# A change to a kernel

A Trainium2 kernel in raw Bass. Each change is traced through the code before it is run; then its result is given, and at the end why.

## The inputs

From the reference program:

~~~python
D_MODEL = 2048
BATCH = 1
SEQ = 1024
DEPTH = 1
RET_HEADS = 4
RET_DK = 128
RET_DV = 256
RET_WIDTH = RET_HEADS * RET_DV
HG_HEADS = 8
HG_DK = 128
HG_DV = 128
HG_WIDTH = HG_HEADS * HG_DV
MIX_WIDTH = RET_WIDTH + HG_WIDTH
RET_CHUNK = 128
HG_CHUNK = 64
ROPE_BASE = 10000.0
EPS = 1e-6
ALPHA = (2.0 * DEPTH) ** 0.25
BETA = (8.0 * DEPTH) ** -0.25
RET_LOG2_DECAY = tuple(5.0 + 7.0 * h / (RET_HEADS - 1) for h in range(RET_HEADS))
SPLITS = (RET_HEADS * RET_DK, RET_HEADS * RET_DK, RET_WIDTH, RET_WIDTH,
          HG_HEADS * HG_DK, HG_HEADS * HG_DK, HG_WIDTH, HG_WIDTH)
IN_WIDTH = sum(SPLITS)
SPLIT_POINTS = [int(v) for v in np.cumsum(SPLITS)[:-1]]
kernel_name = "hymba_retnet_hgrn2_deepnorm_adaln"
_drawn_inputs = setup_inputs
def setup_inputs(seed: int = 0) -> dict:
    key = jax.random.key(seed)
    ks = jax.random.split(key, 12)
    f32 = jnp.float32
    x = jax.random.normal(ks[0], (BATCH, SEQ, D_MODEL), f32)
    c = jax.random.normal(ks[1], (BATCH, D_MODEL), f32)
    offset = jax.random.randint(ks[2], (BATCH, 1), 0, 1024, dtype=jnp.int32)
    positions = (offset + jnp.arange(SEQ, dtype=jnp.int32)[None, :]).astype(jnp.int32)
    w_ada = 0.5 * D_MODEL ** -0.5 * jax.random.normal(ks[3], (DEPTH, D_MODEL, 3 * D_MODEL), f32)
    b_ada = 0.01 * jax.random.normal(ks[4], (DEPTH, 3 * D_MODEL), f32)
    col_scale = jnp.asarray(np.concatenate([
        np.full(n, BETA if j in (2, 6) else 1.0, np.float32) for j, n in enumerate(SPLITS)]))
    w_in = D_MODEL ** -0.5 * jax.random.normal(ks[5], (DEPTH, D_MODEL, IN_WIDTH), f32) * col_scale
    lb_logits = 0.1 * jax.random.normal(ks[6], (DEPTH + 1, HG_HEADS * HG_DK), f32)
    hg_norm_w = 1.0 + 0.02 * jax.random.normal(ks[7], (DEPTH, HG_WIDTH), f32)
    w_out = BETA * MIX_WIDTH ** -0.5 * jax.random.normal(ks[8], (DEPTH, MIX_WIDTH, D_MODEL), f32)
    ln_w = 1.0 + 0.02 * jax.random.normal(ks[9], (DEPTH, D_MODEL), f32)
    ln_b = 0.02 * jax.random.normal(ks[10], (DEPTH, D_MODEL), f32)
    return {"x": x, "c": c, "positions": positions, "w_ada": w_ada, "b_ada": b_ada,
            "w_in": w_in, "lb_logits": lb_logits, "hg_norm_w": hg_norm_w, "w_out": w_out,
            "ln_w": ln_w, "ln_b": ln_b}
def setup_inputs(seed=0):
    import zlib
    import numpy as np
    out = dict(_drawn_inputs(seed))
    spreads = {}
    factors = {'b_ada': 8.0, 'lb_logits': 8.0, 'hg_norm_w': 8.0, 'ln_w': 2.787, 'ln_b': 2.86}
    for name, (base, spread) in spreads.items():
        noise = np.random.default_rng([zlib.crc32(name.encode()), seed]).standard_normal(out[name].shape)
        drawn = base * np.exp(spread * noise) if base else spread * noise
        out[name] = __import__('jax').numpy.asarray(drawn.astype(out[name].dtype))
    for name, factor in factors.items():
        out[name] = (out[name] * factor).astype(out[name].dtype)
    return out
~~~

## The kernel

This version passes the check below. Parts that the changes do not touch are left out, as marked.

~~~python
from contextlib import ExitStack
import numpy as np
import concourse.bass as bass
from concourse import mybir
ACT = mybir.ActivationFunctionType
ALU = mybir.AluOpType
F32 = mybir.dt.float32
F32R = mybir.dt.float32r
U8 = mybir.dt.uint8
I32 = mybir.dt.int32
ds = bass.ds
P = 128
T, D = 1024, 2048
NT, NK = T // P, D // P
# ... lines 15 to 22 left out
STEPS = 8
RING = 4
RET_PANELS = 3 * RET_HEADS
PANELS = RET_PANELS + 4 * PAIRS
# ... lines 27 to 52 left out
def hymba_layer(nc, x, c, positions, w_ada, b_ada, w_in, lb_logits, hg_norm_w, w_out, ln_w, ln_b, out):
# ... lines 54 to 56 left out
    mix_hi_dram = nc.dram_tensor("mixed_hi", (NK, P, T), F32, kind="Internal").ap()
    mix_lo_dram = nc.dram_tensor("mixed_lo", (NK, P, T), F32, kind="Internal").ap()
    gate_dram = nc.dram_tensor("gate_row", (1, D), F32, kind="Internal").ap()
    start = (nc.sbuf_base + 63) // 64 * 64
    def place(name, at, shape, dt=F32):
        size = (int(np.prod(shape[1:])) * (1 if dt == U8 else 4) + 31) // 32 * 32
        assert start + at + size <= nc.sbuf_usable_end, (name, start + at + size - nc.sbuf_usable_end)
        return nc.alloc_sbuf_tensor_at(name, list(shape), dt, offset=start + at), at + size
    KB = 1024
    h_hi, at = place("h_hi", 0, [P, NK, T], F32R)
    h_lo, at = place("h_lo", at, [P, NK, T], F32R)
    H_LO = 64 * KB
    x_in = [place(f"x_in{i}", i * 8 * KB, [P, D])[0] for i in range(XBUFS)]
    angle = place("angle", 48 * KB, [P, T])[0]
    turns = place("turns", 52 * KB, [P, T])[0]
    pos_i = place("pos_i", 56 * KB, [P, T], I32)[0]
    part_t = place("part_t", 56 * KB, [P, T])[0]
    smalls = place("smalls", 60 * KB, [P, P])[0]
    lnx_t = place("lnx_t", H_LO, [P, NK, T])[0]
    w_raw, _ = place("w_raw", at, [P, RING, 512])
    w_low, at = place("w_low", at, [P, RING, 512], F32R)
    w_high, at = place("w_high", at, [P, RING, 512], F32R)
    ident, at = place("ident", at, [P, P])
    ones, at = place("ones", at, [P, P])
    smalls_t, at = place("smalls_t", at, [P, 40])
    vecs, at = place("vecs", at, [P, 96])
    stats, at = place("stats", at, [P, 64])
# ... lines 84 to 88 left out
    one_t = ones[:, 0:1]
    half_pi = vecs[:, 81:82]
    freq_t, sign_t = vecs[:, 82:83], vecs[:, 83:84]
    k_decay, chunk_decay = vecs[:, 84:88], vecs[:, 88:92]
    ln_upper = vecs[:, 64:72]
    head_vecs = vecs[:, 92:96]
    at_buf, at = place("at_buf", at, [P, 2, P])
# ... lines 96 to 101 stand in the diff
    dec_t, at = place("dec_t", at, [P, 2, 2])
    ada_bias = tmp_e[:, 0:32]
    A0 = at
    r_q, at = place("r_q", A0, [P, T])
    r_k, at = place("r_k", at, [P, T])
    r_qx, at = place("r_qx", at, [P, T])
    r_t, at = place("r_t", at, [P, T])
    V0 = at
    r_v, at = place("r_v", at, [P, NT, RET_DV])
    r_g, at = place("r_g", at, [P, 2, T])
    r_o, at = place("r_o", at, [P, 2, T])
    cos_t, at = place("cos_t", at, [P, T])
    sin_t, at = place("sin_t", at, [P, T])
# ... lines 115 to 125 stand in the diff
    Z0 = at
    g_v, at = place("g_v", at, [P, NT, 256])
    g_g, at = place("g_g", at, [P, 2, T])
    g_o, at = place("g_o", at, [P, 2, T])
    lev, at = place("lev", at, [P, 2, NL + 1, 256])
    qe, at = place("qe", at, [P, 2, 256])
    gate_bc = place("gate_bc", A0, [P, D])[0]
    z, at = place("z", Z0, [P, 4, D])
    x_re, at = place("x_re", at, [P, 4, 512])
    late = place("late", 0, [P, NK, T])[0]
    lnw_bc, lnb_bc = late[:, 0:4, 0:512], late[:, 4:8, 0:512]
    main = nc.alloc_psum_tensor("main", [P, 4, 512], F32)
    sc0 = nc.alloc_psum_tensor("sc0", [P, 512], F32)
    sc1 = nc.alloc_psum_tensor("sc1", [P, 512], F32)
    ops = nc.alloc_psum_tensor("ops", [P, 512], F32)
    aux = nc.alloc_psum_tensor("aux", [P, 512], F32)
# ... lines 142 to 158 left out
    ada_used = sem("ada_used")
# ... lines 160 to 165 left out
    gate_used, gate_turned, gate_copied, gate_stored = (
        sem("gate_used"), sem("gate_turned"), sem("gate_copied"), sem("gate_stored"))
    w_loaded = [sem(f"w_loaded{i}") for i in range(RING)]
# ... lines 169 to 184 left out
    mix_in = [sem(f"mix_in{i}") for i in range(NK - 2)]
# ... lines 186 to 192 left out
    def in_step(panel, k):
        return panel * STEPS + (k + 1), k % RING, panel * 2 + (k // RING + 1)
    def out_step(blk, k):
        return blk * BSTEPS + (PANELS * STEPS + k + 1), k % RING, blk * 4 + (PANELS * 2 + k // RING + 1)
# ... lines 197 to 206 left out
    def hg_norm(n, half):
        return n * 2 + (2 * RET_HEADS + half)
    def ret_mix(r, half, e):
        return r * 4 + (2 * half + e)
    def hg_mix(n, half):
        return n * 2 + (4 * RET_HEADS + half)
# ... lines 213 to 219 stand in the diff
    x_t = x[0].rearrange("(t p) n -> p t n", p=P)
    out_t = out[0].rearrange("(t p) n -> p t n", p=P)
    @block.sync
    def _(sp):
        sp.dma_start(ident[:], table_dram[:, 0:P]).then_inc(tables_in, 16)
        sp.dma_start(vecs[:, 82:84], table_dram[:, 9 * P + 8:9 * P + 10]).then_inc(tables_in, 16)
        sp.dma_start(vecs[:, 84:92], table_dram[:, 9 * P:9 * P + 8]).then_inc(tables_in, 16)
        sp.dma_start(pos_i[:], positions.to_broadcast([P, T])).then_inc(pos_in, 16)
        sp.wait_ge(set_up, 1)
        sp.dma_start(smalls[0:16, :], lb_logits.rearrange("a (h p) -> (a h) p", p=P)).then_inc(smalls_in, 16)
        sp.dma_start(smalls[16:24, :], hg_norm_w.rearrange("a (h p) -> (a h) p", p=P)).then_inc(smalls_in, 16)
        sp.dma_start(smalls[24:40, :], c.rearrange("a (k p) -> (a k) p", p=P)).then_inc(smalls_in, 16)
# ... lines 232 to 238 stand in the diff
                sp.dma_start(ada_in[i % 4][:, :, 256 * h:256 * h + 256],
                             cols[:, :, h, 256 * j:256 * j + 256]).then_inc(ada_loaded[i % 4], 16)
        for t in range(NT):
            if t >= XBUFS:
                sp.wait_ge(x_turned, 4 * (t - XBUFS + 1))
            sp.dma_start(x_in[t % XBUFS][:], x_t[:, t, :]).then_inc(x_loaded[t % XBUFS], 16)
            if t >= XBUFS - 1:
                ada(t - XBUFS + 1)
        sp.dma_start(masks[:], masks_dram).then_inc(tables_in, 16)
        def slot_free(panel, k):
            if k >= RING:
                sp.wait_ge(w_used, panel * (STEPS - 1) + (k - RING + 1))
            elif k == RING - 1:
                sp.wait_ge(bank_done[3], panel)
            else:
                sp.wait_ge(w_used, panel * (STEPS - 1) + (k - RING + 2))
        def load_split(col, col2, kp):
            dst = w_raw[:, kp % RING, :].rearrange("p (k n) -> p k n", k=2)
            sp.dma_start(dst[:, :, 0:P], w_in_k[:, 2 * kp:2 * kp + 2, ds(col, P)]).then_inc(w_loaded[kp % RING], 16)
            sp.dma_start(dst[:, :, P:2 * P], w_in_k[:, 2 * kp:2 * kp + 2, ds(col2, P)]).then_inc(w_loaded[kp % RING], 16)
        def load_wide(col, kp):
            dst = w_raw[:, kp % RING, :].rearrange("p (k n) -> p k n", k=2)
            sp.dma_start(dst, w_in_k[:, 2 * kp:2 * kp + 2, ds(col, 2 * P)]).then_inc(w_loaded[kp % RING], 32)
        def panel_loads(panel, first, load):
            for kp in range(first, STEPS):
                slot_free(panel, kp)
                load(kp)
        def qk_load(r, kp):
# ... lines 267 to 284 stand in the diff
            panel_loads(3 * r, 0, lambda kp: qk_load(r, kp))
            panel_loads(3 * r + 1, 0, lambda kp: v_load(r, kp))
            panel_loads(3 * r + 2, 0, lambda kp: load_wide(C_RG + 256 * r, kp))
        def hg_loads(p, last_behind=None):
            base = 4 * p + RET_PANELS
            panel_loads(base, 0, lambda kp: load_split(C_HQ + 256 * p, C_HF + 256 * p, kp))
# ... lines 291 to 293 left out
        with sp.Fori(0, PAIRS) as p:
            hg_loads(p)
        def out_slot_free(blk, k):
            if k >= RING:
                sp.wait_ge(w_used, blk * (BSTEPS - 1) + (PANELS * (STEPS - 1) + k - RING + 1))
            elif k == RING - 1:
                sp.wait_ge(bank_done[3], blk + PANELS)
            else:
                sp.wait_ge(w_used, blk * (BSTEPS - 1) + (PANELS * (STEPS - 1) + k - RING + 2))
        def load_out(blk, nb, k):
            sp.dma_start(w_raw[:, k % RING, :], w_out_k[:, k, ds(nb * 512, 512)]).then_inc(w_loaded[k % RING], 32)
        def load_mixed(m):
            sp.dma_start(h_hi[:, m, :].bitcast(F32), mix_hi_dram[m]).then_inc(mix_in[m], 16)
            sp.dma_start(h_lo[:, m, :].bitcast(F32), mix_lo_dram[m]).then_inc(mix_in[m], 16)
        last = PANELS - 1
        sp.wait_ge(mix_stored, 32 * 28)
        for k in range(RING):
            out_slot_free(0, k)
            load_out(0, 0, k)
            for kp in (k,) if k < 3 else (3, 4, 5, 6, 7):
                if kp < STEPS - 1:
                    sp.wait_ge(w_used, last * (STEPS - 1) + kp + 1)
                else:
                    sp.wait_ge(bank_done[3], PANELS)
# ... lines 318 to 324 left out
        out_loads(0, 0, RING)
        with sp.Fori(1, 4) as nb:
            out_loads(nb, nb)
        with sp.Fori(0, 4) as nb:
            out_loads(nb + 4, nb)
        sp.wait_ge(out_stored, 16 * NT)
        sp.wait_ge(gate_stored, 16)
    @block.tensor
    def _(pe):
        def mm(*a, **k):
            return nc.tensor.matmul(*a, skip_group_check=True, **k)
        pe.wait_ge(tables_in, 48)
        pe.wait_ge(smalls_in, 64)
        nc.tensor.transpose(sc0[:, 0:P], smalls[:], ident[:]).then_inc(smalls_turned, 1)
        for t in range(NT):
            pe.wait_ge(x_normed, t + 1)
            for b in range(4):
                if t >= 1:
                    pe.wait_ge(x_placed, 4 * (t - 1) + b + 1)
                for j in range(4):
                    k = 4 * b + j
# ... lines 346 to 359 stand in the diff
        w_part, h_part = (w_high, w_low), (h_hi, h_lo)
        def panel(pj, turned, hooks, first=False):
            for kp in range(STEPS):
                count, slot, _ = in_step(pj, kp)
                pe.wait_ge(w_lo_ready, count)
                if first and kp < STEPS - 1:
# ... lines 366 to 368 left out
                for b in range(4):
                    if kp == 0 and first:
                        if b == 0:
                            pe.wait_ge(x_placed, 4 * NT)
                    elif kp == 0:
                        pe.wait_ge(bank_read[b], pj)
                    for kk in range(2):
                        k = 2 * kp + kk
                        if turned:
                            cc, half = b // 2, b % 2
                            for i, (wp, hp) in enumerate(parts):
                                last = mm(main[:, b, :], w_part[wp][:, slot, kk * 256 + cc * P:kk * 256 + (cc + 1) * P],
                                          h_part[hp][:, k, half * 512:(half + 1) * 512],
                                          start=(k == 0 and i == 0), stop=(k == NK - 1 and i == 2))
                        else:
                            for ti in range(2):
                                t = 2 * b + ti
                                for i, (hp, wp) in enumerate(parts):
                                    last = mm(main[:, b, ti * 256:(ti + 1) * 256], h_part[hp][:, k, t * P:(t + 1) * P],
                                              w_part[wp][:, slot, kk * 256:(kk + 1) * 256],
                                              start=(k == 0 and i == 0 and ti == 0), stop=(k == NK - 1 and i == 2))
                    if kp == STEPS - 1:
                        last.then_inc(bank_done[b], 1)
                    elif b == 3:
                        last.then_inc(w_used, 1)
                    for hook in hooks(kp, b):
                        hook()
# ... lines 396 to 401 stand in the diff
            mm(sc0[:, 0:P], r_k[:, cs], r_q[:, cs], start=True, stop=True).then_inc(scores_done, 1)
        def ret_kt(r, c):
            cs = slice(c * P, (c + 1) * P)
            if c < 7:
                if not (isinstance(r, int) and r == 0 and c == 0):
# ... lines 407 to 414 stand in the diff
                for b in range(4):
                    pe.wait_ge(bank_read[b], 3 * r + 2)
            pe.wait_ge(at_ready, ret_chunk(r, c + 1))
            if not (isinstance(r, int) and r == 0 and c == 0):
                pe.wait_ge(o_copied, ret_chunk(r, c))
            if c:
                pe.wait_ge(state_ready, ret_upd(r, c))
                pe.wait_ge(qx_ready, r + 1)
            for e in range(2):
                es = slice(e * P, (e + 1) * P)
                last = mm(ops[:, es], r_v[:, c, es], at_buf[:, c % 2, :], start=True, stop=(c == 0))
                if c:
                    last = mm(ops[:, es], state[:, es], r_qx[:, c * P:(c + 1) * P], start=False, stop=True)
            last.then_inc(pv_done, 1)
            if c < 7:
                pe.wait_ge(kt_copied, ret_upd(r, c + 1))
                mm(aux[:, P:P + RET_DV], kt_buf[:, c % 2, :], r_v[:, c, :], start=True, stop=True).then_inc(kv_done, 1)
        def ret_ssum(r, half):
# ... lines 433 to 437 left out
            for e in range(2):
                last = mm(aux[:, :], ones[:], r_t[:, e * 512:(e + 1) * 512], start=(e == 0), stop=(e == 1))
            last.then_inc(ssum_done, 1)
        def hg_score(n, side, c):
# ... lines 442 to 445 left out
            for i in range(NL):
                g = lev[:, u % 2, i, cc * P:(cc + 1) * P]
                bank, col = (sc0, i * P) if i < 4 else (sc1, (i - 4) * P)
                mm(bank[:, col:col + P], g, g, start=True, stop=True)
            cs = slice(c * P, (c + 1) * P)
            mm(sc1[:, 3 * P:4 * P], g_k[:, cs], g_q[:, cs], start=True, stop=True).then_inc(scores_done, 1)
# ... lines 452 to 458 left out
        def hg_apply(n, side, c):
# ... lines 460 to 463 left out
            last = mm(ops[:, 0:P], v, at_buf[:, c % 2, :], start=True, stop=(c == 0))
            if c:
                pe.wait_ge(state_ready, hg_upd(n, c))
                last = mm(ops[:, 0:P], state[:, 0:P], qe[:, u % 2, cc * P:(cc + 1) * P], start=False, stop=True)
            last.then_inc(pv_done, 1)
            if c < 7:
                pe.wait_ge(kt_copied, hg_upd(n, c + 1))
                mm(aux[:, P:2 * P], kt_buf[:, c % 2, :], v, start=True, stop=True).then_inc(kv_done, 1)
        def hg_ssum(n, half, upd):
# ... lines 473 to 475 left out
            mm(aux[:, :], ones[:], tmp_s[:], start=True, stop=True).then_inc(ssum_done, 1)
# ... lines 477 to 512 left out
            return hooks
        def ret_hooks_after(r):
            def hooks(kp, b):
                if b == 0 and kp == 0:
                    return (lambda: ret_apply(r, 7),)
                if b == 2 and kp in (1, 2):
                    return (lambda: ret_ssum(r, kp - 1),)
# ... lines 520 to 526 stand in the diff
                    pe.wait_ge(gate_used, 2 * NK)
                    for j, bank in enumerate((sc0, sc1, ops, aux)):
                        last = mm(bank[:, :], ones[:], gate_sum[:, j * 512:(j + 1) * 512], start=True, stop=True)
                    last.then_inc(gate_turned, 1)
                return (work,)
            return ()
        panel(0, True, next_mod, first=True)
# ... lines 534 to 539 left out
        def pair(p, before):
# ... lines 541 to 545 left out
        pair(0, ret_hooks_after(RET_HEADS - 1))
        with pe.Fori(1, PAIRS) as p:
            pair(p, hg_hooks(2 * p - 2, 2 * p - 1, 24, 8))
        def out_block(blk, half, hooks):
            for k in range(BSTEPS):
                count, slot, _ = out_step(blk, k)
                pe.wait_ge(w_lo_ready, count)
                if isinstance(blk, int) and blk == 0:
                    if k < NK - 2:
                        pe.wait_ge(mix_in[k], 32)
                    else:
                        pe.wait_ge(mlo_ready, LAST_MIX + (1, 3)[k - NK + 2])
                if isinstance(blk, int) and blk == 4 and k == 0:
                    pe.wait_ge(mlo_ready, LAST_MIX + 4)
                for b in range(4):
# ... lines 561 to 563 left out
                    for i, (hp, wp) in enumerate(parts):
                        last = mm(main[:, b, :], h_part[hp][:, k, t * P:(t + 1) * P], w_part[wp][:, slot, :],
                                  start=(k == 0 and i == 0), stop=(k == BSTEPS - 1 and i == 2))
                    if k == BSTEPS - 1:
                        last.then_inc(bank_done[b], 1)
                    elif b == 3:
                        last.then_inc(w_used, 1)
# ... lines 571 to 579 left out
    def _(act):
        fn = nc.scalar.activation
        nc.scalar.preload_act_table_set("natural_log_exp_and_others")
        act.wait_ge(smalls_turned, 1)
        fn(smalls_t[:], sc0[:, 0:40], ACT.Copy)
        fn(ada_bias, sc0[:, 40:72], ACT.Copy).then_inc(smalls_placed, 1)
        act.wait_ge(smalls_placed, 1)
        fn(cond, smalls_t[:, 24:40], ACT.Exp, scale=-1.0).then_inc(cond_exp, 1)
        act.wait_ge(lb_diff, 1)
# ... lines 589 to 595 stand in the diff
            act.drain()
            fn(v, v, ACT.Exp, scale=-0.5)
            act.drain()
            fn(m, m, ACT.Copy, scale=v)
            act.drain()
# ... lines 601 to 606 stand in the diff
                   main[:, b, :].rearrange("p (k n) -> p k n", k=4), ACT.Copy).then_inc(x_placed, 1)
        act.wait_ge(angle_ready, 1)
        fn(turns[:], angle[:], ACT.Abs)
        act.drain()
        fn(cos_t[:], turns[:], ACT.Sin, bias=half_pi, scale=-1.0)
        fn(sin_t[:], angle[:], ACT.Sin)
        act.drain()
        fn(sin_t[:], sin_t[:], ACT.Copy, scale=sign_t).then_inc(trig_ready, 1)
        nc.scalar.preload_act_table_set("natural_log_exp_and_others")
        def w_hi(step):
            count, slot, use = step
            act.wait_ge(w_loaded[slot], use * 32)
            fn(w_high[:, slot, :], w_raw[:, slot, :], ACT.Copy).then_inc(w_hi_ready, 1)
        def lead(pj, k):
            w_hi(in_step(pj, k + LEAD) if k + LEAD < STEPS else in_step(pj + 1, k + LEAD - STEPS))
# ... lines 622 to 627 stand in the diff
                    act.wait_ge(h_ready, k - 1)
                fn(h_tmp[:, k % 2, :], lnx_t[:, k, :], ACT.Identity, bias=shift_t[:, k:k + 1],
# ... lines 630 to 637 stand in the diff
                fn(dst, main[:, b, :], ACT.Copy).then_inc(bank_read[b], 1)
        def ret_read_qk(r, pj):
            if isinstance(r, int):
                act.wait_ge(h_ready, NK - 2)
                act.wait_ge(h_last, 2)
            else:
                act.wait_ge(pv_done, ret_chunk(r, 0))
# ... lines 645 to 651 stand in the diff
        def ret_read_g(r, pj):
            if not isinstance(r, int):
                act.wait_ge(mixed_ready, ret_mix(r, 0, 0))
            read_banks(pj, (r_g[:, 1, 0:512], r_g[:, 1, 512:T]), (2, 3))
        def copy_kt(update, c, scale):
            act.wait_ge(kt_done, update + 1)
            fn(kt_buf[:, c % 2, :], aux[:, 0:P], ACT.Copy, scale=scale).then_inc(kt_copied, 1)
        def ret_chunk_work(r, c_score, c_apply):
            if c_apply is not None:
                act.wait_ge(pv_done, ret_chunk(r, c_apply + 1))
                if c_apply == 0 and not isinstance(r, int):
# ... lines 663 to 681 left out
        def gate_sigmoid(mix, norm, gates):
            act.wait_ge(o_normed, norm)
            act.wait_ge(silu_done, mix) if not (isinstance(mix, int) and mix == 0) else None
            fn(tmp_e[:], gates, ACT.Exp, scale=-1.0)
            act.drain()
            fn(tmp_e[:], tmp_e[:], ACT.Ln, bias=one_t)
            act.drain()
            fn(tmp_e[:], tmp_e[:], ACT.Exp, scale=-1.0).then_inc(gate_ready, 1)
        def mixed_hi(mix, norm, o):
            act.wait_ge(mixed_ready, mix + 1)
            act.wait_ge(ssum_done, norm)
            if not (isinstance(mix, int) and mix == 0):
# ... lines 694 to 704 left out
        def rstd_guard(r, half):
            norm = ret_norm(r, half)
            act.wait_ge(ssum_done, norm + 1)
            if not (isinstance(r, int) and r == 0 and half == 0):
                act.wait_ge(o_normed, norm)
            if not (isinstance(r, int) and r == 0) and half == 0:
# ... lines 711 to 714 left out
        def ret_head(r, first):
            if first:
                pass
            else:
                for kp in range(STEPS):
# ... lines 720 to 725 left out
            for kp in range(STEPS):
# ... lines 727 to 729 left out
                if first and kp == 7:
                    act.wait_ge(gate_turned, 1)
                    for j, bank in enumerate((sc0, sc1, ops, aux)):
                        last = fn(gate_out[0:1, j * 512:(j + 1) * 512], bank[0:1, :], ACT.Copy)
                    last.then_inc(gate_copied, 1)
            for kp in range(STEPS):
                if kp == 0:
                    ret_read_v(r, 3 * r + 1)
                ret_chunk_work(r, kp, kp - 1 if kp else None)
                lead(3 * r + 2, kp)
        ret_head(0, True)
        with act.Fori(1, RET_HEADS) as r:
            nc.scalar.preload_act_table_set("natural_log_exp_and_others")
            ret_head(r, False)
        def hg_read_qf(n, pj, first=False):
            if first:
                act.wait_ge(mix_stored, 32 * 16)
                act.wait_ge(pv_done, 8 * RET_HEADS)
            else:
                act.wait_ge(lev_ready, n * 4)
# ... lines 750 to 755 left out
            act.drain()
            fn(g_b[:], g_b[:], ACT.Ln, bias=one_t)
            fn(g_k[:], g_k[:], ACT.Ln, bias=one_t)
        def hg_log(n):
            act.drain()
# ... lines 761 to 763 left out
            act.drain()
# ... lines 765 to 788 left out
        def hg_mix_work(n, side, half, norm, tail=False):
# ... lines 790 to 792 left out
            if tail:
                act.wait_ge(mixed_ready, mix + 1)
                act.wait_ge(bank_done[3], PANELS)
                fn(h_hi[:, NK - 2 + side, hs], g_o[:, side, hs], ACT.Copy).then_inc(mhi_ready, 1)
# ... lines 797 to 807 left out
        def pair(p, first):
            base = 4 * p + RET_PANELS
            for kp in range(STEPS):
# ... lines 811 to 826 left out
            for kp in range(STEPS):
# ... lines 828 to 831 left out
            for kp in range(STEPS):
# ... lines 833 to 837 left out
            for kp in range(STEPS):
# ... lines 839 to 845 left out
        pair(0, True)
        with act.Fori(1, PAIRS) as p:
            nc.scalar.preload_act_table_set("natural_log_exp_and_others")
            pair(p, False)
        def out_lead(blk, k, last=False):
            k2 = k + LEAD
            if k2 < BSTEPS:
                w_hi(out_step(blk, k2))
            elif not last:
                w_hi(out_step(blk + 1, k2 - BSTEPS))
# ... lines 856 to 865 left out
        def z_rstd(i):
# ... lines 867 to 869 left out
            act.drain()
# ... lines 871 to 883 left out
    def _(dve):
        tt, ts, stt = nc.vector.tensor_tensor, nc.vector.tensor_scalar, nc.vector.scalar_tensor_tensor
# ... lines 886 to 888 left out
        dve.drain()
        tt(lbtmp[:, 0:8], l0, lower, ALU.subtract)
        tt(lbtmp[:, 8:16], l1, lower, ALU.subtract)
        dve.drain()
        nc.vector.memset(half_pi, float(np.pi / 2)).then_inc(lb_diff, 1)
        dve.wait_ge(cond_exp, 1)
        ts(cond, cond, 1.0, None, ALU.add)
        dve.drain()
        nc.vector.reciprocal(cond, cond)
        dve.drain()
        tt(cond, cond, smalls_t[:, 24:40], ALU.mult).then_inc(cond_ready, 1)
        dve.wait_ge(lb_exp, 1)
        tt(lower, lbtmp[:, 0:8], lbtmp[:, 8:16], ALU.add)
        dve.drain()
        nc.vector.reciprocal(upper, lower)
        dve.drain()
        tt(lower, lbtmp[:, 0:8], upper, ALU.mult)
        dve.drain()
        ts(upper, lower, -1.0, 1.0, ALU.mult, ALU.add)
        dve.drain()
        ts(ln_upper, upper, 2.0 ** -60, None, ALU.max)
        ts(lower, lower, 2.0 ** -60, None, ALU.max).then_inc(lb_ready, 1)
# ... lines 911 to 927 stand in the diff
            for j in range(4):
                nc.vector.bn_stats(stats[:, 32 + 6 * j:38 + 6 * j], x_in[t % XBUFS][:, j * 512:(j + 1) * 512])
            dve.drain()
            nc.vector.bn_aggr(stats[:, 2 * t:2 * t + 2], stats[:, 32:56]).then_inc(x_stats, 1)
            if t >= XBUFS:
                ada_add(t - XBUFS)
        def w_lo(step):
            count, slot, _ = step
            dve.wait_ge(w_hi_ready, count)
            tt(w_low[:, slot, :], w_raw[:, slot, :], w_high[:, slot, :].bitcast(F32), ALU.subtract).then_inc(w_lo_ready, 1)
        def lead(pj, k):
            w_lo(in_step(pj, k + LEAD) if k + LEAD < STEPS else in_step(pj + 1, k + LEAD - STEPS))
        def start_step(k):
            return in_step(k // STEPS, k % STEPS)
        def mod_columns(j):
            dve.wait_ge(mod_done, j + 1)
            sums = (sc0, sc1)[j % 2]
            js = slice(2 * j, 2 * j + 2)
            tt(shift_t[:, js], sums[:, 0:2], ada_bias[:, js], ALU.add)
            stt(out=scale1_t[:, js], in0=sums[:, 2:4], scalar=1.0, in1=ada_bias[:, 16 + 2 * j:18 + 2 * j],
                op0=ALU.add, op1=ALU.add).then_inc(mod_ready, 1)
        for j in range(1, NK // 2):
            for i in range(4 * j, 4 * j + 4):
# ... lines 951 to 966 stand in the diff
            if i < 2:
                dve.wait_ge(gate_bias_in, 16)
            else:
# ... lines 970 to 975 stand in the diff
                nc.vector.tensor_copy(dst, main[:, b, :]).then_inc(bank_read[b], 1)
        def rope(x_, pj, banks):
            for b in banks:
                dve.wait_ge(bank_read[b], pj + 1)
            tt(r_t[0:64, :], x_[64:P, :], sin_t[64:P, :], ALU.mult)
            tt(r_t[64:P, :], x_[0:64, :], sin_t[0:64, :], ALU.mult)
            dve.drain()
            tt(x_[:], x_[:], cos_t[:], ALU.mult)
            dve.drain()
        def ret_rope(r, pj):
            dve.wait_ge(trig_ready, 1)
            ts(head_vecs[:, 0:1], k_decay[:, ds(r, 1)], 1.0, None, ALU.mult)
            if not isinstance(r, int):
                dve.wait_ge(ssum_done, ret_norm(r, 0))
            rope(r_q, pj, (0, 1))
            tt(r_q[:], r_q[:], r_t[:], ALU.add)
            dve.drain()
            rope(r_k, pj, (2, 3))
            tt(r_k[:], r_k[:], r_t[:], ALU.add).then_inc(rope_ready, 1)
        def ret_select(r, c):
            dve.wait_ge(scores_done, ret_chunk(r, c + 1))
            if not (isinstance(r, int) and r == 0 and c < 2):
                dve.wait_ge(pv_done, ret_chunk(r, c - 1))
            if isinstance(r, int) and c == 0:
                dve.wait_ge(decay_in, 32)
            tt(at_buf[:, c % 2, :], sc0[:, 0:P], decay_m[:, ds(r, 1), :].rearrange("p a n -> p (a n)"),
               ALU.mult).then_inc(at_ready, 1)
        def ret_update(r, c):
# ... lines 1004 to 1006 left out
            else:
                dve.wait_ge(state_ready, ret_upd(r, c))
                stt(out=state[:], in0=state[:], scalar=chunk_decay[:, ds(r, 1)], in1=aux[:, P:P + RET_DV],
                    op0=ALU.mult, op1=ALU.add).then_inc(state_ready, 1)
        def silu_mul(mix, gates, o, weight):
            dve.wait_ge(gate_ready, mix + 1)
            tt(gates, gates, tmp_e[:], ALU.mult).then_inc(silu_done, 1)
            dve.wait_ge(silu_done, mix + 1)
            if weight is None:
                tt(o, o, gates, ALU.mult).then_inc(mixed_ready, 1)
            else:
                stt(out=o, in0=o, scalar=weight, in1=gates, op0=ALU.mult, op1=ALU.mult).then_inc(mixed_ready, 1)
        def mixed_lo_in_place(mix, side, hs):
            dve.wait_ge(mhi_ready, mix + 1)
            tt(h_lo[:, NK - 2 + side, hs], g_o[:, side, hs], h_hi[:, NK - 2 + side, hs].bitcast(F32),
# ... lines 1022 to 1025 left out
        def ret_after(r, kp):
            if kp in (1, 2):
# ... lines 1028 to 1030 left out
                tt(r_o[:, 0, hs], r_o[:, 0, hs], tmp_e[:], ALU.mult)
                tt(r_o[:, 1, hs], r_o[:, 1, hs], tmp_e[:], ALU.mult).then_inc(o_normed, 1)
            if kp in (3, 4, 5, 6):
                half, e = (kp - 3) // 2, (kp - 3) % 2
                hs = slice(half * 512, (half + 1) * 512)
                if kp == 3:
                    dve.drain()
# ... lines 1038 to 1041 left out
        def ret_read_g(r, pj):
            if not (isinstance(r, int) and r == 0):
                dve.wait_ge(mixed_ready, ret_mix(r, 0, 0))
            read_banks(pj, (r_g[:, 0, 0:512], r_g[:, 0, 512:T]), (0, 1))
        def ret_head(r, first):
            if not first:
                for kp in range(STEPS):
# ... lines 1049 to 1051 left out
                    ret_after(r - 1, kp)
            for kp in range(STEPS):
                if kp == 0:
                    if not first:
                        dve.wait_ge(pv_done, ret_chunk(r, 0))
                    read_banks(3 * r, (r_q[:, 0:512], r_q[:, 512:T]), (0, 1))
                lead(3 * r + 1, kp)
# ... lines 1059 to 1070 stand in the diff
                if kp:
                    ret_update(r, kp - 1)
                ret_select(r, kp)
                lead(3 * r + 2, kp)
        dve.wait_ge(tables_in, 64)
        ret_head(0, True)
        with dve.Fori(1, RET_HEADS) as r:
            ret_head(r, False)
        def hg_read_q(n, pj, first=False):
            if first:
                dve.wait_ge(mix_stored, 32 * 16)
                dve.wait_ge(pv_done, 8 * RET_HEADS)
                dve.wait_ge(ln_ready, 1)
            else:
                dve.wait_ge(lev_ready, n * 4)
                dve.wait_ge(scores_done, hg_chunk(n, 0))
            hg_head(n)
            read_banks(pj, (g_q[:, 0:512], g_q[:, 512:T]), (0, 1))
        def hg_head(n):
            ts(head_vecs[:, 1:2], upper[:, ds(n, 1)], 1.0, None, ALU.mult)
            ts(head_vecs[:, 2:3], lower[:, ds(n, 1)], 1.0, None, ALU.mult)
            ts(head_vecs[:, 3:4], ln_upper[:, ds(n, 1)], 1.0, None, ALU.mult).then_inc(head_ready, 1)
        def hg_cumsum(n):
            dve.wait_ge(logf_ready, n + 1)
            for c in range(8):
                cs = slice(c * P, (c + 1) * P)
                last = nc.vector.tensor_tensor_scan(g_b[:, cs], ones[:], g_b[:, cs], 0.0, ALU.mult, ALU.add)
            last.then_inc(b_ready, 1)
        def hg_args(n, u, first=False):
# ... lines 1100 to 1105 left out
            for i, m in enumerate(LEVELS):
# ... lines 1107 to 1114 left out
        def hg_select(n, c):
# ... lines 1116 to 1118 left out
            tt(a, sc1[:, 3 * P:4 * P], ident[:], ALU.mult)
            dve.drain()
            nc.vector.tensor_copy(a[0:64, 64:P], sc0[0:64, 64:P])
            for i in range(1, NL):
                dve.drain()
                bank, col = (sc0, i * P) if i < 4 else (sc1, (i - 4) * P)
                last = nc.vector.copy_predicated(a, masks[:, (i - 1) * P:i * P], bank[:, col:col + P])
            last.then_inc(at_ready, 1)
        def hg_update(n, c):
# ... lines 1128 to 1130 left out
            else:
                dve.wait_ge(state_ready, hg_upd(n, c))
                stt(out=state[:, 0:P], in0=state[:, 0:P], scalar=dec_t[:, (c // 2) % 2, c % 2:c % 2 + 1],
                    in1=aux[:, P:2 * P], op0=ALU.mult, op1=ALU.add).then_inc(state_ready, 1)
        def hg_scale_o(n, side, half):
            hs = slice(half * 512, (half + 1) * 512)
            dve.wait_ge(rstd_ready, hg_norm(n, half + 1))
            tt(g_o[:, side, hs], g_o[:, side, hs], tmp_e[:], ALU.mult).then_inc(o_normed, 1)
# ... lines 1139 to 1166 left out
        def hg_read_g(pj, n):
            if not isinstance(n, int) or n:
                dve.wait_ge(mixed_ready, hg_mix(n, 0))
            read_banks(pj, (g_g[:, 0, 0:512], g_g[:, 0, 512:T]), (0, 1))
        def pair(p, first):
            base = 4 * p + RET_PANELS
            for kp in range(STEPS):
# ... lines 1174 to 1185 left out
            for kp in range(STEPS):
# ... lines 1187 to 1190 left out
            for kp in range(STEPS):
# ... lines 1192 to 1196 left out
            for kp in range(STEPS):
# ... lines 1198 to 1204 left out
        pair(0, True)
        with dve.Fori(1, PAIRS) as p:
            pair(p, False)
        def out_lead(blk, k, last=False):
            k2 = k + LEAD
            if k2 < BSTEPS:
                w_lo(out_step(blk, k2))
            elif not last:
                w_lo(out_step(blk + 1, k2 - BSTEPS))
        def make_z(blk, nb):
            for b in range(4):
                dve.wait_ge(bank_done[b], blk + (PANELS + 1))
                tt(z[:, b, ds(nb * 512, 512)], main[:, b, :], gate_bc[:, ds(nb * 512, 512)],
                   ALU.mult).then_inc(bank_read[b], 1)
            for b in range(4):
# ... lines 1220 to 1222 left out
                stt(out=zs, in0=x_re[:, b, :], scalar=ALPHA, in1=zs, op0=ALU.mult, op1=ALU.add).then_inc(z_made, 1)
        zst = tmp_s[:, 0:96]
        def z_moments(i, half):
# ... lines 1226 to 1228 left out
            dve.drain()
            nc.vector.bn_aggr(stats[:, 32 + 2 * i:34 + 2 * i], zst[:, 24 * i:24 * i + 24]).then_inc(zvar_ready, 1)
        def z_finish(i, half):
            dve.wait_ge(zrstd_ready, half * 4 + i + 1)
            ts(z[:, i, :], z[:, i, :], stats[:, 32 + 2 * i:33 + 2 * i], stats[:, 33 + 2 * i:34 + 2 * i],
                        ALU.subtract, ALU.mult)
            dve.drain()
            tt(quarters(z[:, i, :]), quarters(z[:, i, :]), lnw_bc, ALU.mult).then_inc(z_scaled, 1)
# ... lines 1237 to 1270 left out
    def _(pool):
        tt = nc.gpsimd.tensor_tensor
        nc.gpsimd.memset(smalls[:], 0.0)
        nc.gpsimd.memset(ones[:], 1.0)
        nc.gpsimd.memset(eps_t, EPS)
        pool.drain()
# ... lines 1277 to 1281 left out
        pool.drain()
        gts(angle[:], turns[:], freq_t, None, ALU.mult)
        pool.drain()
        big = 12582912.0
        gts(turns[:], angle[:], float(1.0 / (2.0 * np.pi)), big, ALU.mult, ALU.add)
        pool.drain()
        gts(turns[:], turns[:], big, None, ALU.subtract)
        rest = 2.0 * np.pi
        for unit in (2.0 ** -5, 2.0 ** -13, 2.0 ** -21, None):
            part = float(np.floor(rest / unit) * unit) if unit else float(np.float32(rest))
            rest -= part
            pool.drain()
            gts(part_t[:], turns[:], part, None, ALU.mult)
            pool.drain()
            tt(angle[:], angle[:], part_t[:], ALU.subtract)
        pool.drain()
        gts(angle[:], angle[:], 3.1415925, -3.1415925, ALU.min, ALU.max).then_inc(angle_ready, 1)
        for k in range(NK - 2):
            pool.wait_ge(h_made, k + 1)
            tt(h_lo[:, k, :], h_tmp[:, k % 2, :], h_hi[:, k, :].bitcast(F32), ALU.subtract).then_inc(h_ready, 1)
        pool.wait_ge(mod_done, NK // 2)
# ... lines 1303 to 1305 left out
        pool.dma_start(gate_sum[0:1, :], b_ada[:, 2 * D:3 * D]).then_inc(gate_bias_in, 16)
        for i in range(2 * NK):
            if i >= 4:
                pool.wait_ge(gate_used, i - 3)
            cols = slice(2 * D + (i % 2) * T, 2 * D + (i % 2 + 1) * T)
            pool.dma_start(gate_in[i % 4][:], w_ada_k[:, i // 2, cols]).then_inc(gate_loaded[i % 4], 16)
        pool.wait_ge(gate_copied, 1)
        pool.dma_start(gate_dram, gate_out[0:1, :]).then_inc(gate_stored, 16)
        def ret_qx(r):
            pool.wait_ge(rope_ready, r + 1)
            if isinstance(r, int):
                pool.wait_ge(decay_in, 32)
            for c in range(8):
                cs = slice(c * P, (c + 1) * P)
                last = tt(r_qx[:, cs], r_q[:, cs], q_decay_m[:, ds(r, 1), :].rearrange("p a n -> p (a n)"), ALU.mult)
            last.then_inc(qx_ready, 1)
# ... lines 1322 to 1328 left out
        def ret_after(r):
            for half in range(2):
# ... lines 1331 to 1336 left out
                tt(r_t[:, 0:512], r_o[:, 0, hs], r_o[:, 0, hs], ALU.mult)
                tt(r_t[:, 512:T], r_o[:, 1, hs], r_o[:, 1, hs], ALU.mult).then_inc(sq_ready, 1)
# ... lines 1339 to 1346 left out
        def hg_levels(n, u):
# ... lines 1348 to 1351 left out
            for i, m in enumerate(LEVELS):
# ... lines 1353 to 1355 left out
                tt(lv[:, :, 0, :], lv[:, :, 0, :], kv[:, :, 0, :], ALU.mult)
                tt(lv[:, :, 1, :], lv[:, :, 1, :], qv[:, :, 1, :], ALU.mult)
            tt(qe[:, buf, :], qe[:, buf, :], q, ALU.mult)
            tt(lev[:, buf, NL, :], lev[:, buf, NL, :], k, ALU.mult).then_inc(lev_ready, 1)
        def hg_squares(n, side, half, free):
# ... lines 1361 to 1364 left out
            tt(tmp_s[:], g_o[:, side, hs], g_o[:, side, hs], ALU.mult).then_inc(sq_ready, 1)
# ... lines 1366 to 1386 left out
        def pair(p, first):
            if not first:
                for kp in range(STEPS):
# ... lines 1390 to 1392 left out
            for kp in range(STEPS):
                window(2 * p, 2 * p + 1, kp)
        pair(0, True)
        with pool.Fori(1, PAIRS) as p:
            pair(p, False)
        for kp in range(STEPS):
            tail_window(HG_HEADS - 2, HG_HEADS - 1, 8 + kp, True)
            if kp == 4:
                pool.wait_ge(scores_done, hg_chunk(HG_HEADS, 0))
                pool.wait_ge(gate_stored, 16)
                pool.dma_start(gate_bc[:], gate_dram.to_broadcast([P, D])).then_inc(gatebc_in, 16)
        def x_pieces(blk, nb, half):
            for b in range(4):
                if not (isinstance(blk, int) and blk == 0):
# ... lines 1407 to 1409 left out
        def finish(half):
            for i in range(4):
                pool.wait_ge(z_scaled, half * 4 + i + 1)
                tt(quarters(z[:, i, :]), quarters(z[:, i, :]), lnb_bc, ALU.add).then_inc(z_done, 1)
# ... lines 1414 to 1419 left out
        pool.dma_start(lnw_bc, ln_w.to_broadcast([P, D]).rearrange("p (a n) -> p a n", a=4)).then_inc(lnwb_in, 16)
        pool.dma_start(lnb_bc, ln_b.to_broadcast([P, D]).rearrange("p (a n) -> p a n", a=4)).then_inc(lnwb_in, 16)
# ... lines 1422 to 1428 left out
_OUTS = [((1, T, D), 'float32')]
def kernel(**inputs):
# ... lines 1431 to 1440 left out
    for i, (shape, dtype) in enumerate(_OUTS):
# ... lines 1442 to 1445 left out
~~~

## The check

Each version is built for the chip and then run in the instruction-level simulator with its race detector on. The run must end, and the outputs must be finite and agree with the reference within bounds. A version can fail by a data race, a semaphore race, a deadlock, NaN or inf, wrong values, a read of memory that it has not written, or a refusal by the build. The simulator fills memory that was never written with NaN and refuses most reads of bytes that still belong to an earlier tile. The race detector takes semaphore waits and drains, with what follows from them, as order. Queue order serves between TensorE's matmuls and transposes, except in the row-tile case below; on another engine it does not order a compute instruction's write after an earlier compute instruction's read, whatever the distance. It also counts as data races, when nothing orders them, two engines on one PSUM bank and 32-partition quadrant, reads included; two matmuls from different row tiles of one tiling mode into one bank and quadrant; and two Pool instructions in which different Q7 cores both read or both write the same 16 partitions, the cores being counted from each operand's start partition. A wait on an engine's compute instruction covers its earlier compute instructions. Most reads of SBUF or PSUM bytes last written under another tensor's name are refused, padding included.

## Change 1, to the kernel above

~~~diff
--- before.py
+++ after.py
@@ -96,6 +96,7 @@
     kt_buf, at = place("kt_buf", at, [P, 2, P])
     state, at = place("state", at, [P, RET_DV])
     tmp_hi, _ = place("tmp_hi", at, [P, 512], F32R)
+    TMP0 = at
     tmp_s, at = place("tmp_s", at, [P, 512])
     tmp_e, at = place("tmp_e", at, [P, 512])
     masks, at = place("masks", at, [P, (NL - 1) * P], U8)
@@ -115,11 +116,12 @@
     decay_m, at = place("decay_m", at, [P, RET_HEADS, P])
     q_decay_m, at = place("q_decay_m", at, [P, RET_HEADS, P])
     ada_in = [place(f"ada_in{i}", o, [P, 4, 512])[0] for i, o in enumerate((V0, V0 + 8 * KB, V0 + 16 * KB, A0 + 8 * KB))]
-    ada_sum = place("ada_sum", V0 + 32 * KB, [P, 2, 512])[0]
+    ada_sum = [[place(f"ada_sum{i}{j}", o, [P, 512])[0] for j, o in enumerate(pair)]
+               for i, pair in enumerate(((V0 + 32 * KB, V0 + 34 * KB), (A0 + 52 * KB, TMP0)))]
     h_tmp = place("h_tmp", A0, [P, 2, T])[0]
     gate_in = [place(f"gate_in{i}", V0 + 4 * KB * i, [P, D // 2])[0] for i in range(4)]
     gate_sum = place("gate_sum", V0 + 16 * KB, [P, D])[0]
-    gate_out = place("gate_out", V0, [P, D])[0]
+    gate_out = place("gate_out", V0 + 8 * KB, [P, D])[0]
     g_q, at = place("g_q", A0, [P, T])
     g_k, at = place("g_k", at, [P, T])
     g_b, at = place("g_b", at, [P, T])
@@ -213,7 +215,7 @@
     def quarters(row):
         return row.rearrange("p (a n) -> p a n", a=4)
     def start_leads(j):
-        return (0, 1) if j == 0 else (2, 3) if j == 1 else (j + 2,) if j < STEPS - 1 else (STEPS + 1, STEPS + 2)
+        return (0, 1, 2) if j == 0 else (j + 2,)
     w_in_k = w_in[0].rearrange("(k p) n -> p k n", p=P)
     w_out_k = w_out[0].rearrange("(k p) n -> p k n", p=P)
     w_ada_k = w_ada[0].rearrange("(k p) n -> p k n", p=P)
@@ -232,7 +234,7 @@
         sp.dma_start(smalls[40:72, :], b_ada[:, 0:2 * D].rearrange("a (k p) -> (a k) p", p=P)).then_inc(smalls_in, 16)
         def ada(i):
             if i >= 4:
-                sp.wait_ge(ada_used, i - 3)
+                sp.wait_ge(ada_used, 4 * (i - 3))
             k, j = 4 * (i % 4), i // 4
             cols = w_ada_k[:, k:k + 4, 0:2 * D].rearrange("p k (s n) -> p k s n", s=2)
             for h in range(2):
@@ -267,18 +269,20 @@
             load_split(C_RQ + P * r, C_RK + P * r, kp)
         def v_load(r, kp):
             load_wide(C_RV + 256 * r, kp)
+        for kp in range(RING):
+            qk_load(0, kp)
         for i in range(5, 8):
             ada(i)
-        for kp in range(RING):
-            qk_load(0, kp)
         for j in range(2, NK // 2):
-            for i in range(4 * j, 4 * j + 4):
-                ada(i)
+            ada(4 * j)
+            ada(4 * j + 1)
             sp.wait_ge(w_used, j - 1)
             if j + 2 < STEPS:
                 qk_load(0, j + 2)
             else:
                 v_load(0, j + 2 - STEPS)
+            ada(4 * j + 2)
+            ada(4 * j + 3)
         panel_loads(1, 2, lambda kp: v_load(0, kp))
         panel_loads(2, 0, lambda kp: load_wide(C_RG, kp))
         with sp.Fori(1, RET_HEADS) as r:
@@ -346,14 +350,15 @@
                     last = nc.tensor.transpose(main[:, b, j * P:(j + 1) * P], x_in[t % XBUFS][:, k * P:(k + 1) * P], ident[:])
                 last.then_inc(x_turned, 1)
         def mod_sums(j):
-            pe.wait_ge(ada_used, 4 * j + 4)
+            pe.wait_ge(ada_used, 16 * j + 16)
             if j >= 2:
                 pe.wait_ge(mod_ready, j - 1)
             elif j == 0:
                 pe.wait_ge(smalls_placed, 1)
             for i in range(4):
-                last = mm((sc0, sc1)[j % 2][:, i:i + 1], ada_sum[:, j % 2, i * P:(i + 1) * P], ones[:, 0:1],
-                          start=(i == 0), stop=True)
+                for part in range(2):
+                    last = mm((sc0, sc1)[j % 2][:, i:i + 1], ada_sum[j % 2][part][:, i * P:(i + 1) * P], ones[:, 0:1],
+                              start=(i == 0 and part == 0), stop=(part == 1))
             last.then_inc(mod_done, 1)
         mod_sums(0)
         parts = ((0, 0), (0, 1), (1, 0))
@@ -396,6 +401,8 @@
         def ret_score(r, c):
             if c == 0:
                 pe.wait_ge(rope_ready, r + 1)
+                if isinstance(r, int):
+                    pe.wait_ge(gate_copied, 1)
             if not (isinstance(r, int) and r == 0 and c == 0):
                 pe.wait_ge(at_ready, ret_chunk(r, c))
             cs = slice(c * P, (c + 1) * P)
@@ -407,8 +414,6 @@
                     pe.wait_ge(state_ready, ret_upd(r, c))
                 if c == 0 and not isinstance(r, int):
                     pe.wait_ge(ssum_read, ret_norm(r, 0))
-                if c == 0 and isinstance(r, int):
-                    pe.wait_ge(gate_copied, 1)
                 nc.tensor.transpose(aux[:, 0:P], r_k[:, cs], ident[:]).then_inc(kt_done, 1)
         def ret_apply(r, c):
             if c == 0:
@@ -520,7 +525,7 @@
                 return ()
             return hooks
         def next_mod(kp, b):
-            return (lambda: mod_sums(kp + 1),) if b == 3 and kp < STEPS - 1 else ()
+            return (lambda: mod_sums(kp + 1),) if b == 1 and kp < STEPS - 1 else ()
         def gate_sums(kp, b):
             if kp == STEPS - 1 and b == 3:
                 def work():
@@ -589,7 +594,7 @@
         fn(lbtmp, lbtmp, ACT.Exp).then_inc(lb_exp, 1)
         act.wait_ge(lb_ready, 1)
         fn(ln_upper, ln_upper, ACT.Ln).then_inc(ln_ready, 1)
-        for t in range(NT):
+        def x_norm(t):
             act.wait_ge(x_stats, t + 1)
             m, v = stats[:, 2 * t:2 * t + 1], stats[:, 2 * t + 1:2 * t + 2]
             fn(v, v, ACT.Ln, bias=eps_t)
@@ -601,6 +606,10 @@
             fn(m, m, ACT.Copy, scale=-1.0)
             act.drain()
             fn(x_in[t % XBUFS][:], x_in[t % XBUFS][:], ACT.Identity, bias=m, scale=v).then_inc(x_normed, 1)
+        x_norm(0)
+        for t in range(NT):
+            if t < NT - 1:
+                x_norm(t + 1)
             for b in range(4):
                 act.wait_ge(x_turned, 4 * t + b + 1)
                 fn(lnx_t[:, 4 * b:4 * b + 4, t * P:(t + 1) * P],
@@ -622,6 +631,8 @@
         def start_step(k):
             return in_step(k // STEPS, k % STEPS)
         for j in range(NK // 2):
+            for k in start_leads(j):
+                w_hi(start_step(k))
             act.wait_ge(mod_ready, j + 1)
             for k in (2 * j, 2 * j + 1):
                 if k >= 2:
@@ -630,8 +641,7 @@
                    scale=scale1_t[:, k:k + 1])
                 act.drain()
                 fn(h_hi[:, k, :], h_tmp[:, k % 2, :], ACT.Copy).then_inc(h_made, 1)
-            for k in start_leads(j):
-                w_hi(start_step(k))
+        w_hi(start_step(STEPS + 2))
         def read_banks(pj, dsts, banks):
             for b, dst in zip(banks, dsts):
                 act.wait_ge(bank_done[b], pj + 1)
@@ -645,7 +655,7 @@
             read_banks(pj, (r_k[:, 0:512], r_k[:, 512:T]), (2, 3))
         def ret_read_v(r, pj):
             if isinstance(r, int):
-                act.wait_ge(gate_stored, 16)
+                act.wait_ge(gate_used, 2 * NK)
             else:
                 act.wait_ge(pv_done, ret_chunk(r, 0))
             read_banks(pj, (r_v[:, 4:6, :], r_v[:, 6:8, :]), (2, 3))
@@ -911,17 +921,16 @@
         dve.wait_ge(cond_ready, 1)
         def ada_add(i):
             dve.wait_ge(ada_loaded[i % 4], 32 * (i // 4 + 1))
-            acc = ada_sum[:, (i // 4) % 2, :]
             if i % 4 == 0 and i >= 8:
                 dve.wait_ge(mod_done, i // 4 - 1)
             for k in range(4):
                 w, c_k = ada_in[i % 4][:, k, :], cond[:, 4 * (i % 4) + k:4 * (i % 4) + k + 1]
-                dve.drain()
-                if i % 4 == 0 and k == 0:
-                    last = ts(acc, w, c_k, None, ALU.mult)
+                acc = ada_sum[(i // 4) % 2][k % 2][:]
+                if i % 4 == 0 and k < 2:
+                    ts(acc, w, c_k, None, ALU.mult).then_inc(ada_used, 1)
                 else:
-                    last = stt(out=acc, in0=w, scalar=c_k, in1=acc, op0=ALU.mult, op1=ALU.add)
-            last.then_inc(ada_used, 1)
+                    dve.wait_ge(ada_used, 4 * i + k - 1)
+                    stt(out=acc, in0=w, scalar=c_k, in1=acc, op0=ALU.mult, op1=ALU.add).then_inc(ada_used, 1)
         for t in range(NT):
             dve.drain()
             dve.wait_ge(x_loaded[t % XBUFS], 16 * (t // XBUFS + 1))
@@ -951,16 +960,16 @@
                 ada_add(i)
                 if i == 4 * j:
                     mod_columns(j - 1)
-            for k in start_leads(j - 1):
-                w_lo(start_step(k))
+                    for k in start_leads(j - 1):
+                        w_lo(start_step(k))
         mod_columns(NK // 2 - 1)
         nc.vector.memset(gate_sum[:], 0.0)
         nc.vector.memset(dec_t[:], 0.0).then_inc(sums_zero, 1)
         for k in (NK - 2, NK - 1):
             dve.wait_ge(h_made, k + 1)
             tt(h_lo[:, k, :], h_tmp[:, k % 2, :], h_hi[:, k, :].bitcast(F32), ALU.subtract).then_inc(h_last, 1)
-        for k in start_leads(NK // 2 - 1):
-            w_lo(start_step(k))
+        w_lo(start_step(STEPS + 1))
+        w_lo(start_step(STEPS + 2))
         def gate_add(i):
             k, hs = i // 2, slice((i % 2) * T, (i % 2 + 1) * T)
             dve.wait_ge(gate_loaded[i % 4], 16 * (i // 4 + 1))
@@ -970,6 +979,9 @@
                 dve.wait_ge(gate_used, i - 1)
             stt(out=gate_sum[:, hs], in0=gate_in[i % 4][:], scalar=cond[:, k:k + 1], in1=gate_sum[:, hs],
                 op0=ALU.mult, op1=ALU.add).then_inc(gate_used, 1)
+        GATE_ADDS = (6, 8, 8, 12, 16, 20, 24, 28, 32)
+        for i in range(GATE_ADDS[0]):
+            gate_add(i)
         def read_banks(pj, dsts, banks):
             for b, dst in zip(banks, dsts):
                 dve.wait_ge(bank_done[b], pj + 1)
@@ -1059,12 +1071,12 @@
                 if kp == 1:
                     ret_rope(r, 3 * r)
                 if first:
-                    for i in range(4 * kp, 4 * kp + 4):
+                    for i in range(*GATE_ADDS[kp:kp + 2]):
                         gate_add(i)
             for kp in range(STEPS):
                 if kp == 0:
                     if first:
-                        dve.wait_ge(gate_stored, 16)
+                        dve.wait_ge(gate_used, 2 * NK)
                     else:
                         dve.wait_ge(pv_done, ret_chunk(r, 0))
                     read_banks(3 * r + 1, (r_v[:, 0:2, :], r_v[:, 2:4, :]), (0, 1))
~~~

### Trace

1. The hunks in order.
- `TMP0`: names the address of `tmp_s`.
- Placement: `ada_sum` becomes four [P, 512] buffers; `gate_out` moves from V0 to V0 + 8 KB.
- `start_leads`: one weight step per j, three at j = 0.
- SP: `ada_used` scaled by 4; `qk_load` goes ahead of `ada(5..7)`; a weight load sits between ada pairs.
- PE: `mod_sums` sums two parts; the `gate_copied` wait moves from `ret_kt` to `ret_score`; `next_mod` hooks at b == 1.
- ACT: `x_norm(t + 1)` runs ahead of the copies of t; `w_hi` precedes the `mod_ready` wait; `ret_read_v` waits on `gate_used` instead of `gate_stored`.
- DVE: `ada_add` has two accumulators with waits for drains; `w_lo` is earlier; `gate_add` follows `GATE_ADDS`; the r_v read waits on `gate_used` instead of `gate_stored`.

2. Addresses. r_q, r_k, r_qx and r_t take 4 KB each, so V0 = A0 + 16 KB. From V0: r_v 0–8 KB, r_g 8–16, r_o 16–24, cos_t 24–28, sin_t 28–32, decay_m 32–34, q_decay_m 34–36. `ada_sum[0]` lies on decay_m and q_decay_m, as the old 4 KB tensor did. `ada_sum[1][0]` is at A0 + 52 KB. With Z0 = A0 + 12 KB, g_v, g_g and g_o reach 36 KB. NL is 7 by the score columns (four in sc0, three in sc1), so lev takes 16 KB up to 52, and qe takes 52–54. The new buffer is exactly qe's bytes, so no space is added. `ada_sum[1][1]` is tmp_s; `ada_bias` is in tmp_e, apart from it.

3. Do later users of those bytes collide with ada_sum? tmp_s, tmp_hi and qe belong to work that follows head chunks, long after `mod_done` 8. The pool waits `mod_done, NK // 2` ahead of the gate DMAs, and the gate adds follow. The decay loads are in lines left out; their address range is unchanged.

4. `ada_add` counts. Instruction (i, k) is increment 4i + k + 1. The accumulator for k was last written by instruction 4i + k − 2, whose increment makes the count 4i + k − 1, which is the wait. For i = 0, k = 2 it is 1; for i = 1, k = 0 it is 3; for i = 31, k = 3 it is 126. A new sum at i = 8 waits `mod_done` ≥ 1, so `mod_sums(0)` has read the old one. PE waits 16j + 16, that is 16 at j = 0 and 128 at j = 7. SP's `ada(4)` waits 4, all four instructions of add 0. These agree.

5. `mod_sums` flags. Only i = 0, part 0 starts, which clears the whole bank's bits; part 1 adds in column 0. Column 1 then finds a clear bit, overwrites, and part 1 adds. The Trainium skill's PSUM page gives this idiom of one first flag per bank with disjoint columns. The hook at b == 1 writes sc0 or sc1 while the main accumulation is in other banks, so no bits of main are cleared.

6. Does the new order close a cycle? PE inside step kp waits for adds up to 4(kp + 1) + 3. SP at j = kp + 1 issues two of those loads, then waits `w_used, kp`, which is step kp − 1's last bank; that is already done. DVE ahead of them needs `mod_done` kp + 1, made in step kp − 1, and w_lo of step kp + 2. ACT makes that w_hi at the start of its j = kp, from a load SP issues after `w_used` kp − 1. For kp = 6: SP j = 7 waits 6, step 5 done. No cycle. Weight steps: j = 0 gives 0, 1, 2, j = 7 gives 9, and then 10. DVE makes 0–8 in the loop, then 9 and 10. The same eleven steps as before, in the same order.

7. `x_norm` ahead. SP issues `ada` up to 4 at t = 7 because the next loop starts at 5, so XBUFS = 4. ACT's `x_norm(t + 1)` needs the load of tile t + 1, which waits for the turning of tile t − 3. That tile's normalisation and copies stand earlier on ACT. PE writes bank b for tile t only after `x_placed, 4 * (t - 1) + b + 1`. No cycle and no new bank conflict.

8. `gate_add` schedule. Six adds, then ranges 6–8, none, 8–12, and so on up to 28–32 at kp = 7: 32 in all, each once. Loads from i = 4 wait `gate_used, i - 3`. `gate_sum` is zeroed after DVE's `mod_columns(7)`, whose `mod_done` 8 follows PE's `ada_used` 128, so the reads of `ada_in[2]` underneath are done.

9. `gate_copied` on PE. `gate_sums` writes sc0, sc1, ops and aux at the end of panel 1. ACT copies them in its panel 1 loop at kp == 7 and increments `gate_copied`. `ret_score(0, 0)` now waits for that before it writes sc0, so ACT's PSUM reads are ordered against the score matmul. The hook order of `ret_kt` is in lines left out, though it consumes the same chunk's data.

10. r_v against the gate buffers. r_v at V0 to V0 + 8 KB now overlaps only `gate_in[0]` and `gate_in[1]`. Both engines wait `gate_used, 2 * NK` = 32, all 32 adds, before writing r_v. That closes r_v.

11. `gate_out` itself. It is 8 KB, D = 2048 fp32, at V0 + 8 to V0 + 16 KB: the bytes of r_g exactly, and of `gate_in[2]` and `gate_in[3]`. ACT's write of partition 0 follows `gate_turned`, which follows `gate_used` 32, so gate_in is settled. The reader is `pool.dma_start(gate_dram, gate_out[0:1, :]).then_inc(gate_stored, 16)`. Who holds back the next writer of those bytes, r_g?

12. The next r_g writers are DVE `read_banks(pj, (r_g[:, 0, 0:512], r_g[:, 0, 512:T]), (0, 1))` and ACT for `r_g[:, 1, ...]`, on all 128 partitions, partition 0 included. Their waits are `mixed_ready, ret_mix(r, 0, 0)` and `bank_done`. For head 0, pj = 2, the first is skipped or asks for 4·0 = 0, and `bank_done` ≥ 3 is PE's panel 2. That panel follows `gate_copied` at most, which orders ACT's write of `gate_out`, not the DMA's read.

13. Can another chain carry the DMA's completion? PE's `qx_ready` comes from pool instructions after the `dma_start`, but the pool only issues the DMA and moves on. The Trainium skill's DMA page gives the completion semaphore as the order an author has. `gate_stored` was waited for in both `ret_read_v` bodies; both are replaced. The remaining printed waits are SP's at its very end and the pool's before `gate_bc`, in the last loop of tail windows, at kp == 4. Both come long after head 0's r_g. The call sites of `ret_read_g` are left out, but its printed body carries no such wait.

14. Weighing. Sums, counts, weight steps and cycles close. What stays open is the DMA read of `gate_out` against the DVE and ACT writes of r_g for head 0. In time the store has all of panel 2 to finish, so values would likely be right, but for this read and these writes the detector takes only waits and drains, with what follows from them, as order. The forecast is a data race on the r_g bytes, unless an unprinted line waits for `gate_stored` first.

Verdict before the run: it fails with a data race (chance of passing: 13 in 100).

### Result

The version failed with a data race.

~~~text
RaceCondition: Single-core race (core 0)
WRITE(r_g_82) without proper synchronization with prior op READ(gate_out_102) that updates gate_stored to 16, but this WRITE only waited on gate_stored >= 0. The prior op is SDMA packets on SWDGE queue 0 (qPoolDynamic) engines 0,1,2,3,4,5,6,7,8,9,10,11,12,13,14,15 (#35 on engine 0).
Prior Instruction I-11932 :  PL DMACopy wait:S[gate_copied]>=1 out=[dt.float32@gate_row_set:[[128, 16], [1, 1], [1, 128]]] in=[dt.float32@gate_out_102_set:[[2048, 1], [128, 16], [1, 128]]] queue=qPoolDynamic mode=Copy oob_is_err=True cce_op=AluOpType.bypass single_packet=False ant_dge_precooked=False  update:S[gate_stored]+=16
Current Instruction I-9533 : DVE TensorCopy wait:S[bank_done0]>=R[DVE_tmp_9530] out=[dt.float32@r_g_82_set:[[2048, 128], [1, 512]]] in=[dt.float32@main_set:[[2048, 128], [1, 512]]]  update:S[bank_read0]++1
~~~

## Trying a fix

Steps 11 to 14 found it: I-11932 reads `gate_out` and raises `gate_stored` to 16, while DVE's r_g write I-9533 waited for 0. Both `ret_read_g` bodies need that wait, ACT's half included, unconditionally: the register in `bank_done0`'s wait points to a loop call, which an integer test would miss.

~~~diff
--- before.py
+++ after.py
@@ -663,4 +663,5 @@
             if not isinstance(r, int):
                 act.wait_ge(mixed_ready, ret_mix(r, 0, 0))
+            act.wait_ge(gate_stored, 16)
             read_banks(pj, (r_g[:, 1, 0:512], r_g[:, 1, 512:T]), (2, 3))
         def copy_kt(update, c, scale):
@@ -1055,4 +1056,5 @@
             if not (isinstance(r, int) and r == 0):
                 dve.wait_ge(mixed_ready, ret_mix(r, 0, 0))
+            dve.wait_ge(gate_stored, 16)
             read_banks(pj, (r_g[:, 0, 0:512], r_g[:, 0, 512:T]), (0, 1))
         def ret_head(r, first):
~~~

Every write of r_g now follows the full count of the store that reads `gate_out`. The store needs only `gate_copied`, from ACT's panel 1 loop, ahead of both waits, so no cycle arises. The semaphore has one increment of 16 and no printed reset, so repeated waits in the head loops pass. Placement is unchanged. The remaining risk is a later race that this one hid, among the moved buffers or left-out lines. Chance of passing: 88 in 100.

The patched version passed the check.

The run confirms that the race is gone and that no further fault shows in the simulator; the patched version was not run on a chip. The patch cures the fault and keeps the whole change. It gives up the overlap of the gate row's store with the `r_g` writes and with whatever follows the waits on DVE and ACT. "Both `ret_read_g` bodies need that wait" is too strong: if the loop reading is right, one wait per engine after `ret_head(0, True)` would serve. Neither engine's wait was tested alone.

## Why change 1 failed

The rule is that an engine's write to a DMA's source must be ordered after the DMA's read; a wait on the full completion count, direct or through a chain, gives that order, and the mere issue of the DMA does not. The Trainium skill's DMA page names the completion semaphore as the order a kernel author has. Before the change, both `gate_stored, 16` waits ahead of head 0's `r_v` writes protected the bytes under `r_v` and every later write of the two engines, `r_g` included. On a chip a late read would store wrong gate values, but most of panel 2 passes first; whether it happens is not run.

The trace in hindsight. Steps 11 to 13 decided it: same bytes, a DMA read, no `gate_stored` wait before the `r_g` write. One step is false. Step 13 says `gate_stored` "was waited for in both `ret_read_v` bodies"; only ACT's stood there, DVE's stood in `ret_head` under `if first`. The conclusion survives, as both were replaced. The numbers recounted hold: offsets to 54 KB, `ada_used` 126 and 128, eleven weight steps, 32 gate adds.

Step 13 rested on left-out call sites. The register in the message points to the loop, so of step 12's "skipped or asks for 4·0 = 0" the second likely applied. The patched version's pass settles the doubts about `ada_sum`, `gate_copied` and the load order for the simulator only.

To carry over. When a DMA's source buffer moves onto another tensor, or its completion waits are weakened, look for a wait on that DMA's semaphore, or a chain that leads from one, ahead of the first later write to those bytes on each writing engine.
